# A change to a kernel

A Trainium2 kernel in Tile. Each change is traced through the code before it is run; then its result is given, and at the end why.

## The inputs

From the reference program:

~~~python
D_MODEL = 1024
BATCH = 1
SEQ = 1024
DEPTH = 2
GRID_W = 64
CTX_LEN = 256
HEAD_DIM = 64
D_CONV = 512
CONV_K = 31
NA_HEADS = 8
NA_MAX_ROWS = 8
NA_COLS = 16
WA_HEADS = 8
WA_KV_HEADS = 2
WA_WINDOW = 128
WA_BLOCK = 128
ROPE_BASE = 10000.0
EPS = 1e-6
D_NA = NA_HEADS * HEAD_DIM
D_WA = WA_HEADS * HEAD_DIM
D_WA_KV = WA_KV_HEADS * HEAD_DIM
SPLIT_SIZES = (2 * D_CONV, D_CONV, D_NA, D_NA, D_NA, D_NA, D_WA, D_WA_KV, D_WA_KV, D_WA, 3 * D_MODEL)
D_IN = sum(SPLIT_SIZES)
SPLIT_POINTS = tuple(int(v) for v in np.cumsum(SPLIT_SIZES)[:-1])
SPLIT_STARTS = (0,) + SPLIT_POINTS
kernel_name = 'hybrid_conv_natten_swa_prefix_dit_block'
_drawn_inputs = setup_inputs
def setup_inputs(seed: int = 0) -> dict:
    key = jax.random.key(seed)
    ks = jax.random.split(key, 24)
    L = DEPTH
    def nrm(k, shape, s):
        return jax.random.normal(k, shape, jnp.float32) * s
    return {
        'x': nrm(ks[0], (BATCH, SEQ, D_MODEL), 1.0),
        'c': nrm(ks[1], (BATCH, D_MODEL), 1.0),
        'ctx': nrm(ks[2], (BATCH, CTX_LEN, D_MODEL), 1.0),
        'c_ctx': nrm(ks[3], (D_MODEL,), 1.0),
        'norm_g': 1.0 + nrm(ks[4], (L, D_MODEL), 0.02),
        'w_ada': nrm(ks[5], (L, D_MODEL, 3 * D_MODEL), 0.5 * D_MODEL ** -0.5),
        'b_ada': nrm(ks[6], (L, 3 * D_MODEL), 0.02),
        'w_in': nrm(ks[7], (L, D_MODEL, D_IN), D_MODEL ** -0.5),
        'conv_w': nrm(ks[8], (L, CONV_K, D_CONV), CONV_K ** -0.5),
        'conv_b': nrm(ks[9], (L, D_CONV), 0.02),
        'cln_g': 1.0 + nrm(ks[10], (L, D_CONV), 0.02),
        'cln_b': nrm(ks[11], (L, D_CONV), 0.02),
        'w_proj_a': nrm(ks[12], (L, D_CONV, D_MODEL), D_CONV ** -0.5),
        'na_q_norm': 1.0 + nrm(ks[13], (L, HEAD_DIM), 0.02),
        'na_k_norm': 1.0 + nrm(ks[14], (L, HEAD_DIM), 0.02),
        'na_rpb': nrm(ks[15], (L, NA_HEADS, 2 * NA_MAX_ROWS - 1, 2 * NA_COLS - 1), 0.1),
        'w_proj_b': nrm(ks[16], (L, D_NA, D_MODEL), D_NA ** -0.5),
        'wa_q_norm': 1.0 + nrm(ks[17], (L, HEAD_DIM), 0.02),
        'wa_k_norm': 1.0 + nrm(ks[18], (L, HEAD_DIM), 0.02),
        'wa_sink': nrm(ks[19], (L, WA_HEADS), 1.0),
        'w_proj_c': nrm(ks[20], (L, D_WA, D_MODEL), D_WA ** -0.5),
        'w_o': nrm(ks[21], (L, D_MODEL, D_MODEL), D_MODEL ** -0.5),
    }
def setup_inputs(seed=0):
    import zlib
    import numpy as np
    out = dict(_drawn_inputs(seed))
    spreads = {}
    factors = {'ctx': 4.247,
     'norm_g': 8.0,
     'b_ada': 5.991,
     'conv_b': 8.0,
     'cln_g': 8.0,
     'cln_b': 8.0,
     'na_q_norm': 8.0,
     'na_k_norm': 8.0,
     'na_rpb': 8.0,
     'wa_q_norm': 8.0,
     'wa_k_norm': 8.0,
     'wa_sink': 8.0}
    for name, (base, spread) in spreads.items():
        noise = np.random.default_rng([zlib.crc32(name.encode()), seed]).standard_normal(out[name].shape)
        drawn = base * np.exp(spread * noise) if base else spread * noise
        out[name] = jnp.asarray(drawn.astype(out[name].dtype))
    for name, factor in factors.items():
        out[name] = (out[name] * factor).astype(out[name].dtype)
    return out
~~~

## The kernel

This version passes the check below. Parts that the changes do not touch are left out, as marked.

~~~python
from contextlib import ExitStack
import numpy as np
import concourse.bass as bass
import concourse.tile as tile
from concourse import mybir
from concourse._compat import with_exitstack
F32 = mybir.dt.float32
F32R = mybir.dt.float32r
I32 = mybir.dt.int32
AF = mybir.ActivationFunctionType
ALU = mybir.AluOpType
AX = mybir.AxisListType
PSUM = bass.MemoryType.PSUM
DRAM = bass.MemoryType.DRAM
L = 2
D = 1024
S = 1024
NC = 256
T = S + NC
EPS = 1e-6
NEG = -3.0e38
FILL_NS = (1975.0, 2300.0)
FIRST_NS = 8000.0
SHARE = (0.8, 0.6)
LOAD_AT = 0
SWITCH_NS = 0.0
BUILD_AT = ((0, 1), (0, 1))
ORDER = ("u1", "u2", "u3", "u4", "g0", "u5", "g1", "g2", "g3")
WF = 4
RF = 2
WU = 8
RU = 5
CVA = 2
END_NS = 4000.0
TL = 2
SOLO = 4
KC = 8
UW = 384
UC = 320
TAPS = 31
CPAD = 15
VP = 8
GROUPS = ((0, 512), (512, 512), (1024, 256))
# ... lines 44 to 53 left out
):
    nc = tc.nc
    def f32(ap):
        return ap.bitcast(F32)
    const = ctx.enter_context(tc.tile_pool(name="const", bufs=1))
    hpool = ctx.enter_context(tc.tile_pool(name="hpool", bufs=1))
    ps_mm = ctx.enter_context(tc.tile_pool(name="ps_mm", bufs=2, space=PSUM))
    ps_s = ctx.enter_context(tc.tile_pool(name="ps_s", bufs=1, space=PSUM))
    ps_t = ctx.enter_context(tc.tile_pool(name="ps_t", bufs=1, space=PSUM))
    ps_pv = ctx.enter_context(tc.tile_pool(name="ps_pv", bufs=1, space=PSUM))
    ps_tr = ctx.enter_context(tc.tile_pool(name="ps_tr", bufs=1, space=PSUM))
    dram = ctx.enter_context(tc.tile_pool(name="dram", bufs=1, space=DRAM))
    c_t = const.tile([128, KC, 2], F32, name="c_t")
    nc.sync.dma_start(out=c_t, in_=cc)
    ident = const.tile([128, 128], F32, name="ident")
    nc.sync.dma_start(out=ident, in_=ident_in)
    ones = const.tile([128, 128], F32, name="ones")
    nc.vector.memset(ones, 1.0)
    sc_t = const.tile([128, KC, 2], F32, name="sc_t")
# ... lines 73 to 75 left out
    small = ctx.enter_context(tc.tile_pool(name="small", bufs=1))
    sp = ctx.enter_context(tc.tile_pool(name="sp", bufs=1))
    x1_d = dram.tile([KC, 128, T], F32, name="x1_d")
    glu_d = dram.tile([4, 128, T], F32, name="glu_d")
    cv_d = dram.tile([4, 128, T], F32, name="cv_d")
    mg_d = {br: dram.tile([KC, 128, T], F32, name=f"mg_{br}_d") for br in "abc"}
    act_d = {br: dram.tile([4, 128, T], F32, name=f"act_{br}_d") for br in "abc"}
    v_d = [[dram.tile([T, 256 if u < 4 else 128], F32, name=f"v_d{l}{u}") for u in range(6)] for l in range(L)]
    qk_d = [[dram.tile([T, 256 if u < 4 else UC], F32, name=f"qk_d{l}{u}") for u in range(6)] for l in range(L)]
    def dump(name, ap):
        if dbg is not None and name in dbg:
            nc.sync.dma_start(out=dbg[name], in_=ap)
    def rsqrt(pool, v, y, tag, bufs):
        shape = list(v.shape)
        a = pool.tile(shape, F32, tag=tag, bufs=bufs, name="rs_a")
        nc.vector.tensor_scalar(a.bitcast(I32), v.bitcast(I32), 1, None, ALU.logical_shift_right)
        nc.vector.tensor_scalar(y.bitcast(I32), a.bitcast(I32), -1, 0x5F3759DF - (1 << 31), ALU.mult, ALU.add)
        for _ in range(3):
            nc.vector.scalar_tensor_tensor(a, y, 0.5, v, ALU.mult, ALU.mult)
            nc.vector.tensor_tensor(a, a, y, ALU.mult)
            nc.vector.scalar_tensor_tensor(y, a, 1.5, y, ALU.subtract, ALU.mult)
    mods = []
    for l in range(L):
        m = const.tile([128, 24, 2], F32, name=f"mod{l}")
        mods.append(m)
    def load_layer_consts(l):
        t = {}
        def ld(nm, src, shape):
            t[nm] = const.tile(shape, F32, tag="lc_" + nm, bufs=2, name=f"lc_{nm}{l}")
            nc.sync.dma_start(out=t[nm], in_=src)
# ... lines 106 to 118 left out
        t["kg"] = const.tile([128, 1], F32, tag="lc_kg", bufs=2, name=f"kg{l}")
# ... lines 120 to 122 left out
    def ada_load(l, j0, pool):
        src = w_ada[l].rearrange("(k p) n -> p k n", p=128)
        ws = []
        for k in range(0, KC, 2):
            w = pool.tile([128, 2, 512], F32, tag="ada", bufs=5, name="w_ada_t")
            nc.sync.dma_start(out=w, in_=src[:, k:k + 2, j0 * 128:j0 * 128 + 512])
            ws.append(w)
        return ws
    def ada_row(ws, ps, pool):
        for k in range(KC):
            nc.tensor.matmul(
                ps[0:2, :], lhsT=sc_t[:, k, :], rhs=ws[k // 2][:, k % 2, :], start=(k == 0), stop=(k == KC - 1)
            )
        row = pool.tile([2, 512], F32, tag="ada_r", bufs=2, name="ada_row")
        nc.vector.tensor_copy(row, ps[0:2, :])
        return row
    def ada_turn(l, lc, j0, row):
        pt = ps_tr.tile([128, 512], F32, tag="tr", name="ada_pt")
        for j in range(4):
            nc.tensor.transpose(pt[:, 2 * j:2 * j + 2], row[:, j * 128:(j + 1) * 128], ident[0:2, 0:2])
        nc.vector.tensor_tensor(
            mods[l][:, j0:j0 + 4, :], pt[:, 0:8].rearrange("p (j c) -> p j c", c=2),
            lc["b_ada"][:, j0:j0 + 4, None].to_broadcast([128, 4, 2]), ALU.add,
        )
    def ada_blocks(items, pool):
        late = []
        def sums():
            while late:
                l, lc, j0, ncol, av = late.pop(0)
                pt = ps_tr.tile([128, 512], F32, tag="tr", name="ada_sum")
                for j in range(2):
                    for c in range(ncol):
                        nc.tensor.matmul(
                            pt[:, 2 * j + c:2 * j + c + 1], lhsT=av[:, c, j * 128:(j + 1) * 128], rhs=ones[:, 0:1],
                            start=True, stop=True
                        )
                nc.vector.tensor_tensor(
                    mods[l][:, j0:j0 + 2, 0:ncol], pt[:, 0:4].rearrange("p (j c) -> p j c", c=2)[:, :, 0:ncol],
                    lc["b_ada"][:, j0:j0 + 2, None].to_broadcast([128, 2, ncol]), ALU.add,
                )
        for l, lc, j0 in items:
            src = w_ada[l].rearrange("(k p) n -> p k n", p=128)
            ncol = 1 if l == L - 1 and j0 >= 16 else 2
            acc = pool.tile([128, 512], F32, tag="acc0", bufs=2, name="ada_acc")
            av = acc.rearrange("p (c n) -> p c n", c=2)
            for k0 in range(0, KC, 2):
                w = pool.tile([128, 512], F32, tag="acc1", bufs=2, name="w_ada_s")
                wv = w.rearrange("p (k n) -> p k n", k=2)
                nc.sync.dma_start(out=wv, in_=src[:, k0:k0 + 2, j0 * 128:j0 * 128 + 256])
                for k in range(k0, k0 + 2):
                    for c in range(ncol):
                        s = sc_t[:, k, c:c + 1]
                        if k == 0:
                            nc.vector.tensor_scalar(av[:, c], wv[:, 0], s, None, ALU.mult)
                        else:
                            nc.vector.scalar_tensor_tensor(
                                av[:, c], wv[:, k - k0], s, av[:, c], ALU.mult, ALU.add
                            )
                yield 2 * ncol * 490.0
                if k0 == 4:
                    sums()
            late.append((l, lc, j0, ncol, av))
        yield 6000.0
        sums()
    def gain_cols(l, lc, g, k0, nk):
        nc.vector.scalar_tensor_tensor(
            g[:, k0:k0 + nk], mods[l][:, 8 + k0:8 + k0 + nk, :], 1.0,
            lc["norm_g"][:, k0:k0 + nk, None].to_broadcast([128, nk, 2]), ALU.add, ALU.mult
        )
    def split_tiles(gi):
        n = GROUPS[gi][1]
        hh = hpool.tile([128, KC, n], F32R, tag=f"hh{gi}", name=f"hh{gi}")
        hl = hpool.tile([128, KC, n], F32R, tag=f"hl{gi}", name=f"hl{gi}")
        return hh, hl
    class Norm:
        def __init__(self, gi, pool, bufs=2):
            self.gi, self.pool, self.n = gi, pool, GROUPS[gi][1]
            self.acc = pool.tile([128, 512], F32, tag=("acc0", "acc1")[gi % 2], bufs=bufs, name="sqa")[:, 0:self.n]
        def add(self, x, k):
            if k == 0:
                nc.scalar.activation(self.acc, x, AF.Square)
                return
            sq = self.pool.tile([128, 512], F32, tag="t", bufs=3, name="sq")
            nc.scalar.activation(sq[:, 0:self.n], x, AF.Square)
            nc.vector.tensor_tensor(self.acc, self.acc, sq[:, 0:self.n], ALU.add)
        def steps(self, l, xt, g):
            n, gi, pool = self.n, self.gi, self.pool
            nb = n // 128
            ps = ps_tr.tile([128, 512], F32, tag="tr", name="ss_ps")
            for j in range(nb):
                nc.tensor.matmul(
                    ps[:, j:j + 1], lhsT=self.acc[:, j * 128:(j + 1) * 128], rhs=ones[:, 0:1], start=True, stop=True
                )
            v = small.tile([128, 4], F32, tag="nv", bufs=2, name="n_var")[:, 0:nb]
            r = small.tile([128, 4], F32, tag="nr", bufs=2, name="n_rstd")[:, 0:nb]
            nc.vector.tensor_scalar(v, ps[:, 0:nb], 1.0 / D, EPS, ALU.mult, ALU.add)
            rsqrt(small, v, r, "na", 2)
            dg = pool.tile([128, 512], F32, tag="t", bufs=3, name="diag")
            for j in range(nb):
                nc.gpsimd.tensor_scalar(dg[:, j * 128:(j + 1) * 128], ident, r[:, j:j + 1], 1.0, ALU.mult, ALU.mult)
            yield
            ps = ps_tr.tile([128, 512], F32, tag="tr", name="sr_ps")
            nc.tensor.matmul(ps[:, 0:n], lhsT=ones, rhs=dg[:, 0:n], start=True, stop=True)
            nc.scalar.activation(self.acc, ps[:, 0:n], AF.Copy)
            yield
            ci = 1 if gi == 2 else 0
            hh, hl = split_tiles(gi)
            h[gi] = (hh, hl)
            for k in range(KC):
                shift = mods[l][:, k, ci:ci + 1]
                nc.vector.scalar_tensor_tensor(xt[:, k, :], xt[:, k, :], g[:, k, ci:ci + 1], self.acc, ALU.mult, ALU.mult)
                nc.scalar.activation(hh[:, k, :], xt[:, k, :], AF.Identity, bias=shift)
                nc.vector.scalar_tensor_tensor(
                    hl[:, k, :], xt[:, k, :], shift, f32(hh[:, k, :]), ALU.add, ALU.subtract
                )
                yield
    def unit_weights(src, pa):
        return [unit_chunk(src, k, pa) for k in range(KC)]
    def unit_chunk(src, k, pa, pool=None):
        n = src.shape[2]
        raw = pa.tile([128, UW], F32, tag="ru", bufs=RU, name="ru")
        nc.sync.dma_start(out=raw[:, 0:n], in_=src[:, k, :])
        if pool is None:
            w = pa.tile([128, 2, UW], F32R, tag="wu", bufs=WU, name="wu")
        else:
            w = pool.tile([128, 2, UW], F32R, tag="wv", bufs=2, name="wu_b")
        nc.scalar.activation(w[:, 0, 0:n], raw[:, 0:n], AF.Copy)
        nc.vector.tensor_tensor(w[:, 1, 0:n], raw[:, 0:n], f32(w[:, 0, 0:n]), ALU.subtract)
        return w
    def wa_rope(v, t, pool, tab):
        nh = v.shape[1]
        r1 = pool.tile([128, 160], F32, tag="r1", bufs=1, name="r1")
        r2 = pool.tile([128, 160], F32, tag="r2", bufs=1, name="r2")
# ... lines 256 to 259 left out
        for e in range(2):
            cs, sn = tab[:, 8 if e else t, 0, :], tab[:, 8 if e else t, 1, :]
            nc.gpsimd.tensor_tensor(a1, vv[:, :, e], cs[:, None, None, :].to_broadcast(bc), ALU.mult)
            nc.gpsimd.tensor_tensor(a2, vv[:, :, e], sn[:, None, None, :].to_broadcast(bc), ALU.mult)
            nc.gpsimd.tensor_tensor(vv[:, :, e, 0], a1[:, :, 0], a2[:, :, 1], ALU.subtract)
            nc.gpsimd.tensor_tensor(vv[:, :, e, 1], a1[:, :, 1], a2[:, :, 0], ALU.add)
    class Unit:
        def __init__(self, l, u, pa, st):
            self.l, self.u, self.pa, self.st = l, u, pa, st
            self.na = u < 4
            self.nh = 4 if self.na else 5
            self.ss = sp.tile([128, 10, 5], F32, tag="ss", bufs=2, name="ss")
            self.rstd = sp.tile([128, 10, 5], F32, tag="rstd", bufs=3, name="rstd")
            if l > 0:
                nc.vector.memset(self.ss[:, 8:10, :], 1.0)
            self.late = []
        def first_col(self, t):
            return 0 if self.l == 0 or t < 8 else (128 if self.na else 256)
        def send(self):
            while self.late:
                dst, src = self.late.pop(0)
                nc.sync.dma_start(out=dst, in_=src)
        def chunk(self, t, k, w, h, ps):
            gi, off = (0, t) if t < 4 else ((1, t - 4) if t < 8 else (2, t - 8))
            hh, hl = h[gi]
            c0 = self.first_col(t)
            for i, (a, b) in enumerate(((hh, 0), (hh, 1), (hl, 0))):
                nc.tensor.matmul(
                    ps[:, c0:UW], lhsT=a[:, k, off * 128:(off + 1) * 128], rhs=w[:, b, c0:UW],
                    start=(k == 0 and i == 0), stop=(k == KC - 1 and i == 2),
                )
            return 3 * max((UW - c0) / 2.4, 107)
        def out(self, t, ps):
# ... lines 293 to 297 left out
            sq = pa.tile([128, UC], F32, tag="sq", bufs=1, name="usq")
# ... lines 299 to 302 left out
            stg = pa.tile([128, UC], F32, tag="stg", bufs=2, name="stg")
# ... lines 304 to 313 left out
            vt = pa.tile([128, 2, 2, 64], F32R, tag="vr", bufs=2, name="vr")
            nv = 2 if na else 1
            pv = ps[:, nqk:UW].rearrange("p (a d) -> p a d", d=64)
            nc.scalar.activation(vt[:, 0:nv, 0, :], pv, AF.Copy)
            nc.vector.tensor_tensor(vt[:, 0:nv, 1, :], pv, f32(vt[:, 0:nv, 0, :]), ALU.subtract)
            self.late.append((
                v_d[l][u][t * 128:(t + 1) * 128, :], f32(vt[:, 0:nv]).rearrange("p a b d -> p (a b d)")
            ))
        def close(self):
            self.send()
            nh = self.nh
            var = sp.tile([128, 10, 5], F32, tag="var", bufs=1, name="var")
            nc.vector.tensor_scalar(var[:, :, 0:nh], self.ss[:, :, 0:nh], 1.0 / 64, EPS, ALU.mult, ALU.add)
            rsqrt(sp, var[:, :, 0:nh], self.rstd[:, :, 0:nh], "nwt", 1)
            self.st[self.u] = self.rstd
    def project_unit(l, u, h, pa, st, ws=None, unit=None, begin=0):
# ... lines 330 to 333 left out
        for t in range(begin, 10):
            ps = mm_tile("u_ps")
            for k in range(KC):
                ns = unit.chunk(t, k, ws[k], h, ps)
# ... lines 338 to 342 left out
    def transposed(src, gi, na):
        t0, nt = ((0, 4), (4, 4), (8, 2))[gi]
        ps = ps_tr.tile([128, 512], F32, tag="tr", name="t_ps")
        for j in range(nt):
            to = ps[:, j * 128:(j + 1) * 128]
            if na and gi < 2:
                to = ps.rearrange("p (b t r c) -> p t r b c", b=8, t=4, r=2)[:, j]
            nc.tensor.transpose(to, src[:, t0 + j, :], ident)
        return ps
    GT = ((0, 4), (4, 8), (8, 10))
    def ordered(na, gi, src, *dst):
        o, n = GROUPS[gi]
        if not na or gi == 2:
            return [src] + [d[:, o:o + n] for d in dst]
        return [src.rearrange("p (b x) -> p b x", b=8)] + [
            d[:, 0:S].rearrange("p (b g x) -> p b g x", b=8, g=2)[:, :, gi] for d in dst
        ]
    def build_head(l, st, u, pb, half, na, kload=None, qload=None, scale=None):
# ... lines 361 to 364 left out
        if kload:
            nm = pb.tile([128, 10, 128], F32, tag="nm", bufs=1, name="nrm")
            for o in (0, 64):
                nc.sync.dma_start(out=nm[:, :, o:o + 64], in_=src[:, :, kload[0]:kload[0] + 64])
            kh = pb.tile([128, T], F32R, tag="kh", bufs=2, name="kh")
            kl = pb.tile([128, T], F32R, tag="kl", bufs=2, name="kl")
            def norm_k(gi):
                a, b = GT[gi]
                nc.gpsimd.tensor_tensor(
                    nm[:, a:b, :], nm[:, a:b, :], rstd[:, a:b, kload[1]:kload[1] + 1].to_broadcast([128, b - a, 128]),
                    ALU.mult
                )
            def turn_k(gi):
                o, n = GROUPS[gi]
                ps = transposed(nm, gi, na)
                func = AF.Copy if isinstance(scale, float) else AF.Identity
                ps, hi, lo = ordered(na, gi, ps[:, 0:n], kh, kl)
                nc.scalar.activation(hi, ps, func, scale=scale)
                nc.vector.scalar_tensor_tensor(lo, ps, scale, f32(hi), ALU.mult, ALU.subtract)
            st["k"] = (kh, kl)
            parts += [(norm_k, turn_k, gi) for gi in range(3)]
        if qload:
            st["nmq"] = pb.tile([128, 10, 128], F32, tag="nmq", bufs=1, name="nrmq")
            nc.sync.dma_start(out=st["nmq"][:, 0:nqt, :], in_=src[:, 0:nqt, qload[0]:qload[0] + 128])
        nmq = st["nmq"]
        qt = pb.tile([128, T], F32R, tag="qst", bufs=2, name="qst")
        st["q"] = qt
        def norm_q(gi):
            if qload:
                a, b = GT[gi]
                v = nmq[:, a:b, :].rearrange("p t (h d) -> p t h d", d=64)
                nc.gpsimd.tensor_tensor(
                    v, v, rstd[:, a:b, qload[1]:qload[1] + 2, None].to_broadcast([128, b - a, 2, 64]), ALU.mult
                )
        def turn_q(gi):
            o, n = GROUPS[gi]
            ps, hi, lo = ordered(na, gi, transposed(nmq, gi, na)[64 * half:64 * half + 64, 0:n], qt[0:64], qt[64:128])
            nc.scalar.activation(hi, ps, AF.Copy)
            nc.vector.tensor_tensor(lo, ps, f32(hi), ALU.subtract)
        parts += [(norm_q, turn_q, gi) for gi in range(3 if l == 0 else 2)]
        yield
        for n, (norm, _, gi) in enumerate(parts):
# ... lines 407 to 411 left out
    def na_build(l, head, st, lc, pb, hs):
        u, hd = head // 2, head % 2
        vc = pb.tile([128, 2, 128], F32R, tag="vc", bufs=2, name="vc")
        vsrc = v_d[l][u][:, hd * 128:hd * 128 + 128]
        yield from build_head(
            l, st, u, pb, hd, True, (128 + hd * 64, 2 + hd), (0, 0) if hd == 0 else None, lc["kg"]
        )
        nc.sync.dma_start(out=f32(vc), in_=vsrc[S:T, :].rearrange("(t p) c -> p t c", p=128))
        hs.update(kk=st["k"], qt=st["q"], vc=vc, vsrc=vsrc)
    def na_tiles(l, head, lc, pb, hs, bias_t, mask_t):
# ... lines 422 to 426 left out
        for n2 in range(5 if l == 0 else 4):
# ... lines 428 to 432 left out
            for i in range(2):
                n = 2 * n2 + i
                if n < 8:
                    b0, b1 = max(n - 1, 0), min(n + 2, 8)
                    w = (b1 - b0) * 128
                    for b in range(b0, b1):
                        if b not in vl:
                            vl[b] = pb.tile([128, 128], F32R, tag="vp", bufs=VP, name="vp")
# ... lines 441 to 447 left out
    def wa_build(l, head, st, lc, pb, hs):
        u, j = 4 + head // 4, head % 4
        yield from build_head(
            l, st, u, pb, j % 2, False, (256, 4) if j == 0 else None, (j * 64, j) if j % 2 == 0 else None, -0.125
        )
        hs.update(kk=st["k"], qt=st["q"])
    def wa_tiles(l, head, st, lc, pb, hs, mask_t):
        kk, qt = hs["kk"], hs["qt"]
        src = v_d[l][4 + head // 4].rearrange("(t p) c -> p t c", p=128)
        if head % 4 == 0:
            vc = pb.tile([128, 2, 128], F32R, tag="vc", bufs=2, name="wvc")
# ... lines 459 to 463 left out
        for n2 in range(5 if l == 0 else 4):
            pair = [None, dst[:, n2 * 256:(n2 + 1) * 256].rearrange("p (g x) -> p g x", g=2), False]
            for i in range(2):
                n = 2 * n2 + i
                if n < 8:
                    b0, b1 = max(n - 1, 0), min(n + 2, 8)
                    w = (b1 - b0) * 128
                    for b in range(b0, b1):
                        if b not in wv:
                            wv[b] = pb.tile([128, 128], F32R, tag="vp", bufs=VP, name="wv")
# ... lines 474 to 484 left out
    class Tile:
        def __init__(self, qt, q0, kk, b0, w, bias, sink, vlist, pair, idx, pb, ctx_first=False):
            self.qt, self.q0, self.kk, self.b0, self.w, self.bias, self.sink = qt, q0, kk, b0, w, bias, sink
            self.vlist, self.pair, self.idx, self.pb = vlist, pair, idx, pb
            self.nch = w // 128 + 2
            self.ctx_first = ctx_first
        def scores(self):
            w, pb, k0 = self.w, self.pb, self.b0 * 128
            q = self.qt[:, self.q0:self.q0 + 128]
            sp = ps_s.tile([128, 1024], F32, tag="s", name="sp")
# ... lines 495 to 503 left out
            self.p = pb.tile([128, 641], F32, tag="p", bufs=TL + 1, name="p")
            if self.sink is not None:
                nc.vector.tensor_copy(self.p[:, n:n + 1], self.sink)
            m = pb.tile([128, 1], F32, tag="nmx", bufs=4, name="nmx")
# ... lines 508 to 516 left out
            self.den = pb.tile([128, 1], F32, tag="den", bufs=4, name="den")
# ... lines 518 to 520 left out
        def weights(self):
            rd = self.pb.tile([128, 1], F32, tag="rd", bufs=4, name="rd")
            nc.vector.reciprocal(rd, self.den)
            p = self.p[:, 0:self.nch * 128]
            nc.gpsimd.tensor_scalar(p, p, rd, 1.0, ALU.mult, ALU.mult)
        def turn(self):
            nch = self.nch
            tp = ps_t.tile([128, 1024], F32, tag="t", name="tp")
            for c in range(nch):
                nc.tensor.transpose(tp[:, c * 128:(c + 1) * 128], self.p[:, c * 128:(c + 1) * 128], ident)
            self.pt = self.pb.tile([128, 5, 2, 128], F32R, tag="pt", bufs=2, name="pt")
            tv = tp[:, 0:nch * 128].rearrange("p (c q) -> p c q", q=128)
            nc.scalar.activation(self.pt[:, 0:nch, 0, :], tv, AF.Copy)
            nc.vector.tensor_tensor(self.pt[:, 0:nch, 1, :], tv, f32(self.pt[:, 0:nch, 0, :]), ALU.subtract)
        def values(self):
            if self.idx == 0:
                self.pair[0] = new_pv()
            pv = self.pair[0][:, self.idx].rearrange("p b c -> p (b c)")
            for c in range(self.nch):
                nc.tensor.matmul(
                    pv, lhsT=self.vlist[c], rhs=self.pt[:, c].rearrange("p i q -> p (i q)"),
                    start=(c == 0), stop=(c == self.nch - 1),
                )
            if self.idx == 1:
                combine(*self.pair, self.pb)
    def combine(pv, dst, na, pb):
        a = pb.tile([128, 2, 128], F32, tag="cb_a", bufs=1, name="cb_a")
        nc.scalar.activation(a, pv[:, :, 1, :], AF.Copy)
        b = pb.tile([128, 2, 128], F32, tag="cb_b", bufs=1, name="cb_b")
        nc.vector.tensor_tensor(b, pv[:, :, 0, :], a, ALU.add)
        e = pb.tile([128, 2, 128], F32, tag="cb_a", bufs=1, name="cb_e")
        nc.scalar.activation(e[0:64], b[64:128], AF.Copy)
        ob = pb.tile([128, 2, 128], F32, tag="ob", bufs=2, name="ob")
        o, b, e = ob[0:64], b[0:64], e[0:64]
        if na:
            o = o.rearrange("p g (i x) -> p i g x", i=2)
            b, e = [v.rearrange("p i (g x) -> p i g x", g=2) for v in (b, e)]
        nc.gpsimd.tensor_tensor(o, b, e, ALU.add)
        flush()
        unsent.append((dst, ob[0:64]))
    unsent = []
    def flush():
        while unsent:
            dst, src = unsent.pop()
            nc.sync.dma_start(out=dst, in_=src)
    def new_pv():
        t = ps_pv.tile([128, 512], F32, tag="pv", name="pv")
        return t.rearrange("p (a b c) -> p a b c", a=2, b=2)
    def load_w(src, pw, eng=nc.gpsimd):
        n = src.shape[1]
        raw = pw.tile([128, 4, 128], F32, tag="rf", bufs=RF, name="rf")
        nc.sync.dma_start(out=raw[:, 0:n, :], in_=src)
        w = pw.tile([128, 2, 4, 128], F32R, tag="wf", bufs=WF, name="wf")
        nc.scalar.activation(w[:, 0, 0:n, :], raw[:, 0:n, :], AF.Copy)
        eng.tensor_tensor(w[:, 1, 0:n, :], raw[:, 0:n, :], f32(w[:, 0, 0:n, :]), ALU.subtract)
        return w
    def load_block(src, pw, eng=(nc.gpsimd, nc.gpsimd)):
        return chunks_of([load_w(src[:, 4 * i:4 * i + 4, :], pw, eng[i]) for i in range(2)])
    def run(gen):
        for _ in gen:
            pass
    class Fill:
        def __init__(self):
            self.items = []
            self.debt = 0.0
            self.done = set()
        def add(self, name, gen):
            self.items.append((name, gen))
        def pull(self, ns):
            self.debt += ns
            while self.debt > 0 and self.items:
                self.step()
            if not self.items:
                self.debt = 0.0
        def step(self):
            try:
                self.debt -= next(self.items[0][1])
            except StopIteration:
                self.done.add(self.items.pop(0)[0])
        def finish(self, name):
            while any(n == name for n, _ in self.items):
                self.step()
            self.debt = 0.0
    def product(w, kn, hx, n, ps):
        hh, hl = hx
        for k in range(kn):
            for i, (b, a) in enumerate(((0, hh), (0, hl), (1, hh))):
                nc.tensor.matmul(
                    ps[:, 0:n], lhsT=w(k, b), rhs=a[:, k, 0:n],
                    start=(k == 0 and i == 0), stop=(k == kn - 1 and i == 2),
                )
            if k < kn - 1:
                yield 3 * max(n / 2.4, 107)
    def chunks_of(ws):
        return lambda k, b: ws[k // 4][:, b, k % 4, :]
    def mm_tile(name):
        return ps_mm.tile([128, 512], F32, tag="mm", name=name)
    flip = [0]
    def s_tile(name):
        flip[0] ^= 1
        if flip[0]:
            return ps_s.tile([128, 1024], F32, tag="s", name=name)
        return ps_t.tile([128, 1024], F32, tag="t", name=name)
    def glu(l, c, h, pa, ngr):
        ws = unit_weights(wG[l, c], pa)
        yield SWITCH_NS
        for gi in range(ngr):
            o, n = GROUPS[gi]
            pg = mm_tile("glu_g")
            yield from product(lambda k, b: ws[k][:, b, 0:128], KC, h[gi], n, pg)
            yield 3 * max(n / 2.4, 107)
            pvv = mm_tile("glu_v")
            yield from product(lambda k, b: ws[k][:, b, 128:256], KC, h[gi], n, pvv)
            for i in range(0, n, 256):
                t = pa.tile([128, UC], F32, tag="stg", bufs=2, name="glu_t")[:, 0:256]
                nc.scalar.activation(t, pg[:, i:i + 256], AF.Tanh, scale=0.5)
                nc.vector.scalar_tensor_tensor(t, t, 1.0, pvv[:, i:i + 256], ALU.add, ALU.mult)
                nc.sync.dma_start(out=glu_d[c][:, o + i:o + i + 256], in_=t)
            yield 3 * max(n / 2.4, 107)
    def conv(l, lo, hi, c, lc, pc):
        n = hi - lo
        cost = n / 0.96 + 220
        a = pc.tile([128, S + 2 * CPAD], F32, tag="cva", bufs=CVA, name="cv_in")
        nc.vector.memset(a[:, 0:CPAD], 0.0)
        nc.vector.memset(a[:, CPAD + n:2 * CPAD + n], 0.0)
        nc.sync.dma_start(out=a[:, CPAD:CPAD + n], in_=glu_d[c][:, lo:hi])
        yield 0.0
        r = pc.tile([128, S], F32, tag="cvr", bufs=2, name="cv_out")[:, 0:n]
        nc.vector.tensor_scalar(
            r, a[:, 0:n], lc["conv_w"][:, c, 0:1], lc["conv_b"][:, c:c + 1], ALU.mult, ALU.add
        )
        odd = None
        for k in range(1, TAPS):
            tap = lc["conv_w"][:, c, k:k + 1]
            if k < SOLO or k % 2 != SOLO % 2:
                nc.vector.scalar_tensor_tensor(r, a[:, k:k + n], tap, r, ALU.mult, ALU.add)
            elif odd is None:
                odd = pc.tile([128, S], F32, tag="cvo", bufs=1, name="cv_odd")[:, 0:n]
                nc.vector.tensor_scalar(odd, a[:, k:k + n], tap, None, ALU.mult)
# ... lines 660 to 665 left out
    def conv_norm(l, gi, lc, pc):
        o, n = GROUPS[gi]
        nb = n // 128
        step = n / 0.96 + 160
        xs = []
        for c in range(4):
            a = pc.tile([128, 512], F32, tag=f"ln_x{gi}{c}", bufs=1, name="ln_in")
            nc.sync.dma_start(out=a[:, 0:n], in_=cv_d[c][:, o:o + n])
            xs.append(a[:, 0:n])
        acc = pc.tile([128, 512], F32, tag=f"ln_s{gi}", bufs=1, name="ln_s")[:, 0:n]
        yield 0.0
        nc.vector.tensor_tensor(acc, xs[0], xs[1], ALU.add)
        for c in (2, 3):
            nc.vector.tensor_tensor(acc, acc, xs[c], ALU.add)
        yield 3 * step
        ps = ps_tr.tile([128, 512], F32, tag="tr", name="ln_ps")
        nc.tensor.matmul(ps[:, 0:n], lhsT=ones, rhs=acc, start=True, stop=True)
        for c in range(4):
            nc.vector.scalar_tensor_tensor(xs[c], ps[:, 0:n], -1.0 / 512, xs[c], ALU.mult, ALU.add)
            sq = acc if c == 0 else ps_pv.tile([128, 512], F32, tag="pv", name="ln_sq")[:, 0:n]
            nc.scalar.activation(sq, xs[c], AF.Square)
            if c > 0:
                nc.vector.tensor_tensor(acc, acc, sq, ALU.add)
        yield 7 * step
        ps = ps_tr.tile([128, 512], F32, tag="tr", name="ln_ps2")
        for j in range(nb):
            nc.tensor.matmul(
                ps[:, j:j + 1], lhsT=acc[:, j * 128:(j + 1) * 128], rhs=ones[:, 0:1], start=True, stop=True
            )
        v = small.tile([128, 4], F32, tag="nv", bufs=2, name="n_var")[:, 0:nb]
        r = small.tile([128, 4], F32, tag="nr", bufs=2, name="n_rstd")[:, 0:nb]
        nc.vector.tensor_scalar(v, ps[:, 0:nb], 0.25 / 512, EPS, ALU.mult, ALU.add)
        rsqrt(small, v, r, "na", 2)
        for j in range(nb):
            nc.gpsimd.tensor_scalar(acc[:, j * 128:(j + 1) * 128], ident, r[:, j:j + 1], 1.0, ALU.mult, ALU.mult)
        yield 2500.0
        ps = ps_tr.tile([128, 512], F32, tag="tr", name="ln_pr")[:, 0:n]
        nc.tensor.matmul(ps, lhsT=ones, rhs=acc, start=True, stop=True)
        for c in range(4):
            nc.vector.tensor_tensor(xs[c], xs[c], ps, ALU.mult)
            nc.scalar.activation(
                xs[c], xs[c], AF.Identity, scale=lc["cln_g"][:, c:c + 1], bias=lc["cln_b"][:, c:c + 1]
            )
        yield 4 * step
        for c in range(4):
            nc.scalar.activation(acc, xs[c], AF.Tanh)
            nc.vector.scalar_tensor_tensor(xs[c], acc, 1.0, xs[c], ALU.add, ALU.mult)
            nc.sync.dma_start(out=act_d["a"][c][:, o:o + n], in_=xs[c])
        yield 4 * step
    def in_turns(gens):
        gens = list(gens)
        while gens:
            for g in list(gens):
                cost = next(g, None)
                if cost is None:
                    gens.remove(g)
                else:
                    yield cost
    def gate(w, h, gi, t):
        n = GROUPS[gi][1]
        ps = mm_tile("gt_ps")
        yield from product(w, KC, h[gi], n, ps)
        nc.scalar.activation(t, ps[:, 0:n], AF.Tanh, scale=0.5)
        nc.vector.scalar_tensor_tensor(t, t, 1.0, ps[:, 0:n], ALU.add, ALU.mult)
        yield 3 * max(n / 2.4, 107)
    def gated(br, c, gi, t, ov, og):
        o, n = GROUPS[gi]
        a0, a1 = t, ov[:, 0:n]
        if br == "b" and gi < 2:
            a0 = a0.rearrange("p (r b c) -> p r b c", r=8, b=8)
            a1 = a1.rearrange("p (b r c) -> p r b c", b=8, r=8)
        nc.gpsimd.tensor_tensor(a0, a0, a1, ALU.mult)
        nc.scalar.activation(og[gi][0][:, c, :], t, AF.Copy)
        nc.gpsimd.tensor_tensor(og[gi][1][:, c, :], t, f32(og[gi][0][:, c, :]), ALU.subtract)
    def gated_tiles(po, ngr):
        og = []
        for gi in range(ngr):
            n = GROUPS[gi][1]
            og.append((
                po.tile([128, 4, n], F32R, tag=f"ogh{gi}", name=f"ogh{gi}"),
                po.tile([128, 4, n], F32R, tag=f"ogl{gi}", name=f"ogl{gi}"),
            ))
        return og
    I0 = {"a": 0, "b": 4, "c": 8}
    J0 = {"a": 12, "b": 20, "c": 28}
    class Pace:
        def __init__(self, gen, share):
            self.gen, self.share, self.credit = gen, share, 0.0
        def pull(self, ns):
            self.credit += ns * self.share
            while self.credit > 0:
                cost = next(self.gen, None)
                if cost is None:
                    self.credit = -1e12
                else:
                    self.credit -= cost
        def finish(self):
            run(self.gen)
    def along(gen, side):
        for ns in gen:
            side.pull(ns)
    def merge_gates(l, h, pw, ngr, merges):
        flip = 0
        while merges.ready:
            br, f, w = merges.ready.pop(0)
            for gi in range(ngr):
                o, n = GROUPS[gi]
                flip ^= 1
                ps = s_tile("mg_ps") if merges.wide and flip else mm_tile("mg_ps")
                yield from product(w, KC, h[gi], n, ps)
                t = pw.tile([128, 512], F32, tag="t", bufs=3, name="mg_t")
                nc.scalar.activation(t[:, 0:n], ps[:, 0:n], AF.Tanh, scale=0.5)
                nc.scalar.dma_start(out=mg_d[br][f][:, o:o + n], in_=t[:, 0:n])
                yield 3 * max(n / 2.4, 107)
            merges.load(l, pw)
    class Merges:
        def __init__(self):
            self.todo = [(br, f) for br in "bca" for f in range(KC)]
            self.ready, self.wide = [], False
        def load(self, l, pw):
            if self.todo:
                br, f = self.todo.pop(0)
                eng = nc.vector if self.wide else nc.gpsimd
                self.ready.append((br, f, load_block(wF[l, J0[br] + f], pw, (eng, eng))))
    def gate_blocks(l, br, h, pw, px, og, ngr, side):
        ws = [load_block(wF[l, I0[br]], pw)]
        for c in range(4):
# ... lines 793 to 795 left out
            for gi in range(ngr):
                o, n = GROUPS[gi]
                ov = px.tile([128, 544], F32, tag="cv", bufs=1, name="ov")
                nc.sync.dma_start(out=ov[:, 0:n], in_=act_d[br][c][:, o:o + n])
                t = pw.tile([128, 512], F32, tag="t", bufs=3, name="gt_t")[:, 0:n]
                along(gate(w, h, gi, t), side)
                gated(br, c, gi, t, ov, og)
    def project(l, br, pw, og, y, first, ngr, side, then=None):
        pi = "abc".index(br)
        wps = [chunks_of([load_w(wP[l, pi, f], pw)]) for f in range(2)]
        flip = 0
        for f in range(KC):
            wp = wps.pop(0)
            if f + 2 < KC:
                wps.append(chunks_of([load_w(wP[l, pi, f + 2], pw)]))
            for gi in range(ngr):
                o, n = GROUPS[gi]
                t = pw.tile([128, 512], F32, tag="t", bufs=3, name="mg_in")
                nc.sync.dma_start(out=t[:, 0:n], in_=mg_d[br][f][:, o:o + n])
                flip ^= 1
                pp = s_tile("pp_ps") if flip else mm_tile("pp_ps")
                along(product(wp, 4, og[gi], n, pp), side)
                side.pull(3 * max(n / 2.4, 107))
                if first:
                    nc.vector.scalar_tensor_tensor(y[gi][:, f, :], t[:, 0:n], 1.0, pp[:, 0:n], ALU.add, ALU.mult)
                else:
                    nc.vector.scalar_tensor_tensor(t[:, 0:n], t[:, 0:n], 1.0, pp[:, 0:n], ALU.add, ALU.mult)
                    eng = nc.vector if then else nc.gpsimd
                    eng.tensor_tensor(y[gi][:, f, :], y[gi][:, f, :], t[:, 0:n], ALU.add)
            if then:
                then(f)
    def output_pass(l, gis, y, ysp, pw, xsrc, norms=None, side=iter(())):
        dst = out if l == L - 1 else x1_d
        def load(f):
            xr = {}
            for gi in gis:
                o, n = GROUPS[gi]
                xr[gi] = pw.tile([128, 512], F32, tag="t", bufs=3, name="xr")
                nc.sync.dma_start(out=xr[gi][:, 0:n], in_=xsrc[f][:, o:o + n])
            return load_block(wO[l, f], pw, (nc.vector, nc.vector)), xr
        nxt = load(0)
        for f in range(KC):
            w, xr = nxt
            for gi in gis:
                o, n = GROUPS[gi]
                ci = 1 if gi == 2 else 0
                ps = s_tile("wo_ps") if (f * len(gis) + gi) % 2 else mm_tile("wo_ps")
                run(product(w, KC, ysp[gi], n, ps))
                if gi == gis[0] and f + 1 < KC:
                    nxt = load(f + 1)
                nc.vector.scalar_tensor_tensor(
                    y[gi][:, f, :], ps[:, 0:n], mods[l][:, 16 + f, ci:ci + 1], xr[gi][:, 0:n], ALU.mult, ALU.add
                )
                nc.gpsimd.dma_start(out=dst[f][:, o:o + n], in_=y[gi][:, f, :])
                if norms:
                    norms[gi].add(y[gi][:, f, :], f)
            next(side, None)
            next(side, None)
    def sched():
        return tc.manual_schedule(engines={mybir.EngineType.PE})
    def attention(l, st, lc, pb, fill):
        need = {0: 0, 2: 1, 4: 2, 6: 3, 8: 4, 12: 5}
        info = [{} for _ in range(16)]
        mask_t = pb.tile([128, 896], F32, name="mask_t")
        nc.sync.dma_start(out=mask_t, in_=wa_mask)
        bias_t = [pb.tile([128, 640], F32, name=f"bias{i}") for i in range(2)]
        for bt in bias_t:
            nc.gpsimd.memset(bt[:, 384:640], 0.0)
        def build(i):
            if i in need:
                fill.finish(f"u{need[i]}")
            if i < 8:
                return na_build(l, i, st, lc, pb, info[i])
            return wa_build(l, i - 8, st, lc, pb, info[i])
        first = build(0)
        next(first)
        fill.pull(FIRST_NS)
        for _ in first:
            fill.pull(1500.0)
        last = []
        for i in range(16):
            nxt = None
            tiles = na_tiles(l, i, lc, pb, info[i], bias_t, mask_t) if i < 8 else wa_tiles(l, i - 8, st, lc, pb, info[i], mask_t)
            for n, tile_ in enumerate(tiles):
# ... lines 880 to 887 left out
                if nxt is not None and (n == LOAD_AT or n > BUILD_AT[l][i % 2]):
                    next(nxt, None)
                fill.pull(f * 0.5)
                if len(last) > TL:
                    last[-TL - 1].values()
                last = last[-TL:] + [tile_]
            if nxt is not None:
                run(nxt)
        for i in range(TL, 0, -1):
            last[-i].turn()
            last[-i - 1].values()
        last[-1].values()
        flush()
    def advance(gen, tiles):
        for _ in range(KC * tiles):
            next(gen)
    ctx.enter_context(sched())
    h = {}
    state = {}
    def wa_tables(l, pb):
        state["rope"] = pb.tile([128, 9, 2, 16], F32, name="rope_t")
        nc.sync.dma_start(out=state["rope"], in_=rope)
        state["gain"] = pb.tile([128, 5, 64], F32, name="wa_gain_t")
        nc.sync.dma_start(out=state["gain"], in_=wa_gain[l])
    def side_pool(l, nm, left):
        return tc.tile_pool(name=f"{nm}{l}", bufs=1, reuse_waits="tile", side="left" if left == (l == 0) else "right")
    lcg = load_layer_consts(0)
    lc = next(lcg)
    spa = ExitStack()
    pa = spa.enter_context(side_pool(0, "pa", True))
    with side_pool(0, "st", False) as st:
        xs = {gi: st.tile([128, KC, GROUPS[gi][1]], F32, name=f"x{gi}") for gi in range(3)}
        def load_x(gi, parts):
            o, n = GROUPS[gi]
            for k in range(0, KC, KC // parts):
                e = k + KC // parts
                nc.sync.dma_start(out=xs[gi][:, k:e, :], in_=xT[k:e, :, o:o + n].rearrange("k p t -> p k t"))
        g = const.tile([128, KC, 2], F32, tag="gcol", name="gcol0")
# ... lines 926 to 928 left out
        for k in range(KC):
            norm.add(xs[0][:, k, :], k)
        step = norm.steps(0, xs[0], g)
        next(step)
        row = ada_row(wa[0], mm_tile("ada_ps"), st)
        wa[8] = ada_load(0, 8, st)
        next(step)
        ada_turn(0, lc, 0, row)
        row = ada_row(wa[8], mm_tile("ada_ps"), st)
        units = [Unit(0, u, pa, state) for u in range(2)]
        ws0, ws1 = [], {}
        def load_units(lo, hi):
            for k in range(lo, hi):
                ws0.append(unit_chunk(wU[0, 0], k, pa))
                ws1[k] = unit_chunk(wU[0, 1], k, pa, st)
# ... lines 944 to 946 left out
        gain_cols(0, lc, g, 0, 4)
        m = [mm_tile("u_ps") for _ in range(2)]
        two = [ps_s.tile([128, 1024], F32, tag="s", name="u_ps"), ps_t.tile([128, 1024], F32, tag="t", name="u_ps")]
        pvb = ps_pv.tile([128, 512], F32, tag="pv", name="u_ps")
# ... lines 951 to 953 left out
        def by_chunk(k):
            next(step)
            for u, t, ps in begun:
                units[u].chunk(t, k, (ws0, ws1)[u][k], h, ps)
                if k == KC - 1:
                    units[u].out(t, ps)
# ... lines 960 to 962 left out
        row = ada_row(wa[4], ps_tr.tile([128, 512], F32, tag="tr", name="ada_ps"), st)
# ... lines 964 to 968 left out
        row = ada_row(wa[12], ps_tr.tile([128, 512], F32, tag="tr", name="ada_ps"), st)
# ... lines 970 to 977 left out
        load_units(7, 8)
        run(lcg)
        norm = Norm(1, st, 1)
        for k in range(KC):
            norm.add(xs[1][:, k, :], k)
        step1 = norm.steps(0, xs[1], g)
        next(step1)
        by_chunk(6)
        next(step1)
        by_chunk(7)
        run(step1)
        unit0 = project_unit(0, 0, h, pa, state, ws0, units[0], 4)
        advance(unit0, 2)
        norm = Norm(2, st, 1)
        for k in range(KC):
            norm.add(xs[2][:, k, :], k)
        step = norm.steps(0, xs[2], g)
        next(step)
        advance(unit0, 1)
        run(step)
        run(unit0)
    for l in range(L):
        ngr = 3 if l == 0 else 2
# ... lines 1001 to 1004 left out
        def end_fill():
            spa.close()
            pools["pw"] = sw.enter_context(side_pool(l, "pw", True))
            pools["mg"] = merge_gates(l, h, pools["pw"], ngr, merges)
            merges.load(l, pools["pw"])
            merges.load(l, pools["pw"])
            yield END_NS
# ... lines 1012 to 1020 left out
        def side_norm():
            for c in range(4):
                yield from conv(l, 0, S, c, lc, pools["pc"])
                if ngr == 3:
                    yield from conv(l, S, T, c, lc, pools["pc"])
            yield from in_turns(conv_norm(l, gi, lc, pools["pc"]) for gi in range(ngr))
# ... lines 1027 to 1034 left out
        with side_pool(l, "pc", True) as pools["pc"]:
            norming = Pace(side_norm(), SHARE[0])
            along(pools["mg"], norming)
            if l + 1 < L:
                lcg = load_layer_consts(l + 1)
                lc_next = next(lcg)
                run(lcg)
            og = gated_tiles(po, ngr)
            gate_blocks(l, "b", h, pw, pools["pc"], og, ngr, norming)
            norming.finish()
        px = sw.enter_context(side_pool(l, "px", True))
        py = sw.enter_context(side_pool(l, "py", True))
        y = {gi: py.tile([128, KC, GROUPS[gi][1]], F32, name=f"y{gi}") for gi in range(ngr)}
# ... lines 1048 to 1051 left out
        for br in "bca":
            if br != "b":
                og = gated_tiles(po, ngr)
                gate_blocks(l, br, h, pw, px, og, ngr, side)
            if br == "a":
                break
            project(l, br, pw, og, y, br == "b", ngr, side)
        ysp = {gi: split_tiles(gi) for gi in range(ngr)}
        def split_y(f):
            for gi in range(ngr):
                nc.scalar.activation(ysp[gi][0][:, f, :], y[gi][:, f, :], AF.Copy, scale=0.25)
                nc.vector.scalar_tensor_tensor(
                    ysp[gi][1][:, f, :], y[gi][:, f, :], 0.25, f32(ysp[gi][0][:, f, :]), ALU.mult, ALU.subtract
                )
        project(l, "a", pw, og, y, False, ngr, side, lambda f: f and split_y(f - 1))
        side.finish()
        split_y(KC - 1)
        spo.close()
        xsrc = xT if l == 0 else x1_d
        if l + 1 == L:
            output_pass(l, (0, 1), y, ysp, pw, xsrc)
            sw.close()
            return
        spa = ExitStack()
        pa = spa.enter_context(side_pool(l + 1, "pa", True))
        lc = lc_next
        g = const.tile([128, KC, 2], F32, tag="gcol", name=f"gcol{l + 1}")
        gain_cols(l + 1, lc, g, 0, KC)
        norms = {gi: Norm(gi, px) for gi in range(3)}
        output_pass(l, (0,), y, ysp, pw, xsrc, norms)
        h = {}
        def first_norm():
            yield
            yield from norms[0].steps(l + 1, y[0], g)
        step = first_norm()
        output_pass(l, (1, 2), y, ysp, pw, xsrc, norms, step)
        run(step)
        ws0 = unit_weights(wU[l + 1, 0], pa)
        unit0 = project_unit(l + 1, 0, h, pa, state, ws0)
        steps = [norms[gi].steps(l + 1, y[gi], g) for gi in (1, 2)]
        advance(unit0, 1)
        next(steps[0])
        next(steps[1])
        advance(unit0, 1)
        for step in steps:
            run(step)
        run(unit0)
        sw.close()
_ORDER = [
    "xT", "cc", "w_ada", "b_ada", "norm_g", "wU", "wG", "wF", "wP", "wO", "conv_w", "conv_b", "cln_g", "cln_b",
    "na_gain", "wa_gain", "na_bias", "wa_sink", "wa_mask", "rope", "ident_in",
]
def _layout(inp):
    f = np.float32
    a = {k: np.asarray(v) for k, v in inp.items()}
    r = {}
    xt = np.concatenate([a["x"][0], a["ctx"][0]], axis=0).T
    r["xT"] = xt.reshape(KC, 128, T)
    r["cc"] = np.stack([a["c"][0].reshape(KC, 128).T, a["c_ctx"].reshape(KC, 128).T], axis=-1)
    r["w_ada"] = a["w_ada"]
    cols = lambda v, n: v.reshape(L, n, 128).transpose(0, 2, 1)
    r["b_ada"] = cols(a["b_ada"], 24)
    r["norm_g"] = cols(a["norm_g"], KC)
    w = a["w_in"]
    us = []
    for u in range(4):
        us.append(np.concatenate([w[:, :, b + u * 128:b + (u + 1) * 128] for b in (1536, 2048, 2560)], axis=-1))
    for g in range(2):
        us.append(np.concatenate([
            w[:, :, 3584 + g * 256:3584 + (g + 1) * 256], w[:, :, 4096 + g * 64:4096 + (g + 1) * 64],
            w[:, :, 4224 + g * 64:4224 + (g + 1) * 64]], axis=-1))
    r["wU"] = np.stack(us, axis=1).reshape(L, 6, KC, 128, UW).transpose(0, 1, 3, 2, 4)
    r["wG"] = np.stack([
        np.concatenate([w[:, :, 512 + c * 128:640 + c * 128], w[:, :, c * 128:128 + c * 128]], axis=-1)
        for c in range(4)], axis=1).reshape(L, 4, KC, 128, 256).transpose(0, 1, 3, 2, 4)
    starts = [1024, 3072, 4352] + [4864 + 512 * i for i in range(6)]
    blocks = np.concatenate([w[:, :, s:s + 512] for s in starts], axis=-1)
    r["wF"] = blocks.reshape(L, KC, 128, 36, 128).transpose(0, 3, 2, 1, 4)
    r["wP"] = np.stack([a["w_proj_a"], a["w_proj_b"], a["w_proj_c"]], axis=1).reshape(
        L, 3, 4, 128, KC, 128).transpose(0, 1, 4, 3, 2, 5)
    r["wO"] = a["w_o"].reshape(L, KC, 128, KC, 128).transpose(0, 3, 2, 1, 4)
    r["conv_w"] = a["conv_w"].reshape(L, TAPS, 4, 128).transpose(0, 3, 2, 1)
    for n in ("conv_b", "cln_g", "cln_b"):
        r[n] = cols(a[n], 4)
    r["na_gain"] = np.stack([np.concatenate([a[n]] * 2, axis=-1) for n in ("na_q_norm", "na_k_norm")], axis=-1)
    r["wa_gain"] = np.broadcast_to(
        np.stack([a["wa_q_norm"]] * 4 + [a["wa_k_norm"]], axis=1)[:, None], (L, 128, 5, 64))
# ... lines 1139 to 1163 left out
def kernel(**inputs):
# ... lines 1165 to 1168 left out
    args = [
        nc.dram_tensor("in_" + n, arrays[n].shape, mybir.dt.from_np(arrays[n].dtype), kind="ExternalInput").ap()
        for n in _ORDER
    ]
    args.append(nc.dram_tensor("out_y", (KC, 128, S), F32, kind="ExternalOutput").ap())
# ... lines 1174 to 1179 left out
~~~

## The check

Each version is built for the chip and then run in the instruction-level simulator with its race detector on. The run must end, and the outputs must be finite and agree with the reference within bounds. A version can fail by a data race, a semaphore race, a deadlock, NaN or inf, wrong values, a read of memory that it has not written, or a refusal by the build. The simulator fills memory that was never written with NaN and refuses most reads of bytes that still belong to an earlier tile. Tile gives a tile its slot at its first write; tiles of one tag take their slots in the order in which the code first writes them, while other ready work may be reordered; a deadlock over slots is found when the kernel is built.

## Change 1, to the kernel above

~~~diff
--- before.py
+++ after.py
@@ -178,7 +178,7 @@
                             nc.vector.scalar_tensor_tensor(
                                 av[:, c], wv[:, k - k0], s, av[:, c], ALU.mult, ALU.add
                             )
-                yield 2 * ncol * 490.0
+                yield 4 * 490.0
                 if k0 == 4:
                     sums()
             late.append((l, lc, j0, ncol, av))
@@ -615,7 +615,7 @@
         return lambda k, b: ws[k // 4][:, b, k % 4, :]
     def mm_tile(name):
         return ps_mm.tile([128, 512], F32, tag="mm", name=name)
-    flip = [0]
+    flip, turns = [0], [0]
     def s_tile(name):
         flip[0] ^= 1
         if flip[0]:
@@ -723,7 +723,8 @@
                     yield cost
     def gate(w, h, gi, t):
         n = GROUPS[gi][1]
-        ps = mm_tile("gt_ps")
+        turns[0] ^= 1
+        ps = s_tile("gt_ps") if turns[0] else mm_tile("gt_ps")
         yield from product(w, KC, h[gi], n, ps)
         nc.scalar.activation(t, ps[:, 0:n], AF.Tanh, scale=0.5)
         nc.vector.scalar_tensor_tensor(t, t, 1.0, ps[:, 0:n], ALU.add, ALU.mult)
@@ -736,7 +737,8 @@
             a1 = a1.rearrange("p (b r c) -> p r b c", b=8, r=8)
         nc.gpsimd.tensor_tensor(a0, a0, a1, ALU.mult)
         nc.scalar.activation(og[gi][0][:, c, :], t, AF.Copy)
-        nc.gpsimd.tensor_tensor(og[gi][1][:, c, :], t, f32(og[gi][0][:, c, :]), ALU.subtract)
+        eng = nc.vector if c == 3 else nc.gpsimd
+        eng.tensor_tensor(og[gi][1][:, c, :], t, f32(og[gi][0][:, c, :]), ALU.subtract)
     def gated_tiles(po, ngr):
         og = []
         for gi in range(ngr):
@@ -1091,10 +1093,14 @@
         steps = [norms[gi].steps(l + 1, y[gi], g) for gi in (1, 2)]
         advance(unit0, 1)
         next(steps[0])
+        advance(unit0, 1)
+        next(steps[0])
         next(steps[1])
-        advance(unit0, 1)
         for step in steps:
-            run(step)
+            for _ in range(2 * KC):
+                next(unit0)
+                if _ % 2 == 0:
+                    next(step)
         run(unit0)
         sw.close()
 _ORDER = [
~~~

### Trace

1. The diff, hunk by hunk.
 - `ada_blocks`: the yielded cost goes from `2 * ncol * 490.0` to `4 * 490.0`. No buffer is touched.
 - `flip, turns = [0], [0]`: a new one-element list.
 - `gate`: its accumulator alternates between `s_tile("gt_ps")` (pool `ps_s` tag "s", or `ps_t` tag "t", 1024 fp32) and `mm_tile("gt_ps")` (tag "mm").
 - `gated`: the subtract into `og[gi][1][:, c, :]` runs on Vector when `c == 3`, otherwise on GpSimd.
 - End of layer 0: the steps of `norms[1]` and `norms[2]` are interleaved with `unit0` by fixed counts, and `run(step)` is gone. This touches tags `hh1`, `hl1`, `hh2`, `hl2`, "tr", "t" and the `u_ps` tiles.

2. The cost hunk. With `ncol` 2 both forms give 1960. With `ncol` 1 (`l == L - 1 and j0 >= 16`) the value rises from 980 to 1960. `Pace.pull` only subtracts it from the credit, so less side work is taken per pull. Could work be left over? `side.finish()` calls `run(self.gen)`, which drains the rest before `split_y(KC - 1)` and before `gain_cols(l + 1, ...)`. The creation of `side` is in lines 1048 to 1051, left out, but the finish is printed. Nothing breaks here.

3. `gate` and PSUM. Bytes: an "s" or "t" tile is 4 KiB, two banks; "mm" has two slots of one bank; "pv" and "tr" have one each. That is 2 + 2 + 2 + 1 + 1 = 8 banks, unchanged, since no new tag or buf appears. `product` writes `ps[:, 0:n]` with n at most 512, so each output stays in the first bank of its tile. Its first matmul has `start=(k == 0 and i == 0)` and nothing else opens a group in that bank.

4. Slot order for `gate`. First calls: `turns` becomes 1, `s_tile` sets `flip` to 1 and gives "s"; the second call gives "mm"; the third gives "t" if no other `s_tile` call came between. Can an older "s" or "t" holder remain unreleased? Attention ends with `last[-1].values()`, whose `pt` was copied out of `tp` in `turn`. Gates are then read by `Tanh` and by `scalar_tensor_tensor` directly after `product`. The printed side generators, `conv`, `conv_norm` and `ada_blocks`, take "tr" and "pv" only. One gate is open at a time, because `along(gate(...), side)` finishes before `gated`. `project` opens its `pp` afterwards. No cycle over slots follows.

5. Names. `turns[0] ^= 1` mutates an element of a list in the enclosing scope, so no local binding arises. The local `flip` in `merge_gates` and `project` is separate and `s_tile` reads the outer one.

6. `gated` on Vector. Operands are `t` (SBUF F32), `og[gi][0]` viewed as F32 and `og[gi][1]` (SBUF F32R), all starting at partition 0. The operation is an elementwise subtract, legal for Vector. The reader of `og` in `project` depends on the tile, so Tile orders it across engines. Part of `gate_blocks` is left out, but the call to `gated` is printed.

7. The last hunk: count the yields of `Norm.steps`. Call 1 ends at the first `yield`, after `diag`. Call 2 ends at the second, after `nc.scalar.activation(self.acc, ps[:, 0:n], AF.Copy)`. Call 3 creates the pair by `split_tiles(gi)`, sets `h[gi]`, handles k = 0 and yields. Call 3 + k handles chunk k. Chunk 7 therefore needs call 10. Call 11 would raise StopIteration.

8. Count the yields of `unit0`. Part of `project_unit` is left out, but `advance` makes `KC * tiles` calls for a number of tiles, so eight calls make one token tile. First `advance(unit0, 1)`: t = 0. `next(steps[0])`: call 1. Second `advance`: t = 1. `next(steps[0])`: call 2. `next(steps[1])`: call 1 of the gi = 2 generator.

9. The loop with `step = steps[0]`. It has 16 trips with `next(unit0)` each, so t = 2 and t = 3, both reading `h[0]`. `next(step)` runs for `_` = 0, 2, ..., 14, eight times: calls 3 to 10. Trip 0 handles k = 0, trip 8 handles k = 4, trip 14 handles k = 7. `h[1]` is complete before t = 4. Nothing raises StopIteration, as call 11 is not made.

10. The loop with `step = steps[1]`. `unit0` gives t = 4 and t = 5, reading `h[1]`, complete by step 9. `next(step)` again runs eight times, but only call 1 had been made, so these are calls 2 to 9. Trip 0: call 2, the `sr_ps` broadcast. Trip 2: call 3, k = 0, the first write of the new `hh2` and `hl2`. Trip 8: call 6, k = 3. Trip 14: call 9, k = 6. Call 10, which would write `hh[:, 7, :]` and `hl[:, 7, :]` for gi = 2, is not made.

11. Is call 10 made later? After the loop come `run(unit0)` and `sw.close()`. `steps` is not used again in the printed text; `run(step)` was the removed line. Chunk 7 of `h[2]` stays unwritten.

12. Is it read? `run(unit0)` goes through t = 6 to 9. For t = 8, `chunk` takes `(2, t - 8)`, that is gi = 2 and off = 0. At k = 7 the matmul has `lhsT=a[:, k, off * 128:(off + 1) * 128]` with a = `hh`: bytes [:, 7, 0:128]. In layer 1 `first_col(8)` is 128 for a neighbourhood unit, which narrows `rhs` and the output only, while `lhsT` is read in full. The loop `for t in range(begin, 10)` is printed, so t = 8 is reached.

13. What lies in those bytes? Tag `hh2` in `hpool` has one buffer. The preceding holder is `ysp[2][0]` from `split_tiles(2)`, whose chunk 7 was written by `split_y(KC - 1)`. The slot passed to the new `hh2` at its k = 0 write. Chunk 7 still carries the old tile's bytes, finite values that the simulator refuses to hand out. So the failure is the refused read, before any numbers can be compared.

14. Remaining orderings in this hunk. "tr" has one buffer: `ss_ps` and `sr_ps` of gi = 1 come before `ss_ps` of gi = 2, each read before the next is needed. `norms[1]` keeps its own `acc`, tag "acc1". These close without a fault.

15. Weighing. The PSUM alternation, the engine switch and the cost change hold up. The fixed count fits `steps[0]`, which had two calls in advance, and falls one short for `steps[1]`, which had one. That omission is fixed by Python control flow, so it occurs on every schedule. The forecast is a refused read of `hh2` chunk 7 at layer 1, unit 0, t = 8.

Verdict before the run: it reads memory that it has not written, or goes out of bounds (chance of passing: 3 in 100).

### Result

The version read memory that it had not written, or went out of bounds.

~~~text
RuntimeError: Attempt to read data for sbuf tensor hh2_16976 (id: 2499) accessed memory that's potentially conflicting with
  - hh2_15224 (line 194, id: 2298)
~~~

## Trying a fix

Steps 10 to 13 found this: `hh2_16976` is the new `h[2]` tile, read in chunk 7, which `steps[1]` never wrote; `hh2_15224`, made at line 194, is the earlier `ysp[2]` tile. A repair must make call 10 before `run(unit0)` reaches t = 8.

~~~diff
--- before.py
+++ after.py
@@ -1102,4 +1102,5 @@
                 if _ % 2 == 0:
                     next(step)
+            run(step)
         run(unit0)
         sw.close()
~~~

`run(step)` after each inner loop makes call 10 of `steps[1]`, so chunk 7 of `hh2` and `hl2` is written before t = 6 is traced. For `steps[0]` it only ends the generator and emits nothing. No tile or buffer is added, and the interleaving stays. The remaining risk is a fault in layer 1 that the refused read hid, such as in its gates or slot use; layer 0 has already run the same gate code. Chance of passing: 90 in 100.

The patched version passed the check.

The run confirms that the repaired version passes in the simulator; it was not run on a chip. The patch cures the fault: the write of chunk 7 is now made for both `hh2` and `hl2`. It gives up no part of the change, since `run(step)` adds no write for `steps[0]` and one chunk for `steps[1]`. The PSUM, Vector and cost hunks passed along with it, and none was tested alone.

## Why change 1 failed

The deciding rule is that for most reads, a matmul's `lhsT` among them, a tile may be read only where it has been written since it took its slot; bytes of an earlier tile do not count. It comes from the check and the message, and the missing write comes from the code. Before the change, `run(step)` ran both generators to their end.

A chip would be harmed too (not run): the code supplies no write on any schedule, so context tokens in layer 1 would be projected with stale `ysp[2]` data in one of eight chunks.

The trace in hindsight. The forecast was right, by the right cause. Steps 7 and 10 decided it, and steps 11 to 13 carried it to the read and to the previous holder, which fits the two `hh2` names in the message. Step 8 rested on the left-out body of `project_unit`, inferring eight calls per tile from `advance`. The patch's statement that chunk 7 is written before t = 6 rests on the same left-out lines. Step 4's "s", "mm", "t" sequence assumed the parity of `flip` at the first gate, which earlier `s_tile` calls can change, with no effect on its finding.

To carry over. When a generator that writes tile chunks is no longer run to its end but advanced by a fixed count, add up all the calls made before, inside and after the loop, separately for each generator, and compare the sum with the number of the call that makes the last write that is read.
